# A change to a kernel

A Trainium2 kernel in raw Bass. Each change is traced through the code before it is run; then its result is given, and at the end why.

## The inputs

From the reference program:

~~~python
D_MODEL = 2048
BATCH = 1
SEQ = 256
DEPTH = 2
HEAD_DIM = 128
N_HEADS = D_MODEL // HEAD_DIM
BLOCK = 128
GRID_W = 64
ROW_WIN = 8
COL_WIN = 16
A_HEADS = N_HEADS // 2
B_HEADS = N_HEADS // 2
DIFF_QK_DIM = HEAD_DIM // 2
LAMBDA_INIT = 0.2
C_HEADS = N_HEADS // 2
C_PATTERNS = ((128, 1), (512, 4), (2048, 16))
C_GROUPS = len(C_PATTERNS)
D_HEADS = N_HEADS // 2
D_KV_HEADS = D_HEADS // 4
D_HALF_WINDOW = 128
ROPE_THETA = 500000.0
ROPE_FRACTION = 4
RMS_EPS = 1e-6
NEG_INF = -1e30
EVEN_IN_WIDTHS = (
    A_HEADS * HEAD_DIM, A_HEADS * HEAD_DIM, A_HEADS * HEAD_DIM, A_HEADS * HEAD_DIM,
    B_HEADS * 2 * DIFF_QK_DIM, B_HEADS * 2 * DIFF_QK_DIM, B_HEADS * HEAD_DIM, B_HEADS * HEAD_DIM,
)
EVEN_OUT = A_HEADS * HEAD_DIM + B_HEADS * HEAD_DIM
ODD_OUT = C_HEADS * HEAD_DIM + D_HEADS * HEAD_DIM
kernel_name = "hybrid_natten_diff_dilated_swa_encoder"
_drawn_inputs = setup_inputs
def setup_inputs(seed: int = 0) -> dict:
    key = jax.random.key(seed)
    ks = jax.random.split(key, 16)
    d = D_MODEL
    def nrm(k, shape, scale):
        return jax.random.normal(k, shape, jnp.float32) * scale
    even_in = sum(EVEN_IN_WIDTHS)
    odd_in = sum(ODD_IN_WIDTHS)
    return {
        "x": nrm(ks[0], (BATCH, SEQ, D_MODEL), 1.0),
        "l0_pre_g": 1.0 + nrm(ks[1], (d,), 0.05),
        "l0_w_in": nrm(ks[2], (d, even_in), d ** -0.5),
        "l0_rpb": nrm(ks[3], (A_HEADS, 2 * ROW_WIN - 1, 2 * COL_WIN - 1), 0.5),
        "l0_lam_q1": nrm(ks[4], (DIFF_QK_DIM,), 0.1),
        "l0_lam_k1": nrm(ks[5], (DIFF_QK_DIM,), 0.1),
        "l0_lam_q2": nrm(ks[6], (DIFF_QK_DIM,), 0.1),
        "l0_lam_k2": nrm(ks[7], (DIFF_QK_DIM,), 0.1),
        "l0_subln_g": 1.0 + nrm(ks[8], (HEAD_DIM,), 0.05),
        "l0_w_out": nrm(ks[9], (EVEN_OUT, d), EVEN_OUT ** -0.5),
        "l0_post_g": 1.0 + nrm(ks[10], (d,), 0.05),
        "l1_pre_g": 1.0 + nrm(ks[11], (d,), 0.05),
        "l1_w_in": nrm(ks[12], (d, odd_in), d ** -0.5),
        "l1_sink": nrm(ks[13], (D_HEADS,), 1.0),
        "l1_w_out": nrm(ks[14], (ODD_OUT, d), ODD_OUT ** -0.5),
        "l1_post_g": 1.0 + nrm(ks[15], (d,), 0.05),
    }
def setup_inputs(seed=0):
    import zlib
    import numpy as np
    out = dict(_drawn_inputs(seed))
    spreads = {}
    factors = {'l1_sink': 8.0}
    for name, (base, spread) in spreads.items():
        noise = np.random.default_rng([zlib.crc32(name.encode()), seed]).standard_normal(out[name].shape)
        drawn = base * np.exp(spread * noise) if base else spread * noise
        out[name] = jnp.asarray(drawn.astype(out[name].dtype))
    for name, factor in factors.items():
        out[name] = (out[name] * factor).astype(out[name].dtype)
    return out
~~~

## The kernel

This version passes the check below. Parts that the changes do not touch are left out, as marked.

~~~python
from contextlib import ExitStack
import numpy as np
import concourse.bass as bass
from concourse import mybir
ALU = mybir.AluOpType
ACT = mybir.ActivationFunctionType
AX_X = mybir.AxisListType.X
F32 = mybir.dt.float32
F32R = mybir.dt.float32r
P = 128
SEQ = 256
D_MODEL = 2048
NT = SEQ // P
KT = D_MODEL // P
NB = 512
CK = 4
CHUNKS = KT // CK
HEAD = 128
UH = NB // HEAD
BODY = 3 * CHUNKS
RAW = 4
SPLIT = 3
NEG = -1.0e30
EPS = 1e-6
OUT_BLOCKS = D_MODEL // NB
GRID_W = 64
ROWS = SEQ // GRID_W
RPB_R, RPB_C = 15, 31
SCALE = HEAD ** -0.5
SCALE_B = (HEAD // 2) ** -0.5
LAMBDA_INIT = 0.2
CREDIT = 1
CREDITED = ("o_full", "o_taken", "pt_full", "pt_ready", "probs_ready", "unit_done", "o_squared", "roped")
BODIES = (5, 8)
LAYER_CHUNKS = [n * BODY + CHUNKS + OUT_BLOCKS * CHUNKS for n in BODIES]
CHUNK0 = (0, LAYER_CHUNKS[0])
ALL_CHUNKS = sum(LAYER_CHUNKS)
OUT_ORDER = ([(0, c) for c in range(3)] + [(1, c) for c in range(3)] + [(0, 3), (1, 3)]
             + [(2, c) for c in range(4)] + [(3, c) for c in range(4)])
OUT_SET = (1, 2, 0, 1)
START = ((0, 0), (1, 0), (0, 1), (1, 1), (2, 0), (2, 1), (3, 0), (3, 1))
GATE_SLOTS = (0, 1, 3, 5)
TURN_SLOTS = (2, 4, 5, 7)
OUT_SLOTS = tuple(CHUNKS + OUT_ORDER.index((n, 3)) + 1 for n in range(OUT_BLOCKS - 1))
LAST = CHUNKS + len(OUT_ORDER) - 1
RS_WAITS = {(0, 0): 1, (0, 2): 2, (1, 0): 3}
HEADS = (16, 48)
UNITS = (4, 11)
PROJ0 = (0, 3 * BODIES[0] + 1)
PARTS = ((0, 0), (0, 1), (1, 0))
CONST_COLS = {}
# ... lines 52 to 56 left out
CONST_N = _at
class Unit:
    def __init__(self, kind, layer, body, index, step=0, mask=None):
        self.kind, self.layer, self.mask = kind, layer, mask
        self.step = step
        self.body = body + step
        self.index = index + step
        self.heads = 8 if kind == "D" else UH
    def head(self, j):
        return CREDIT + UH * self.index + j
    def plain(self, j):
        return UH * self.index + j - (2 * UH if self.layer else 0)
    def diff(self, j):
        return UH * self.index + j - 2 * UH
    def at(self, j):
        return 5 + 2 * j if self.kind == "D" else 5 + 4 * j
    def fills(self, h):
        if self.kind == "D":
            return {2: (0, 1), 3: (2, 3), 4: (4,)}.get(h, ())
        return {2: (0, 1), 4: (2, 3)}.get(h, ())
    def stages(self, h, *offsets):
        return [j for j in range(self.heads) if h - self.at(j) in offsets]
ATTENTION = [
    ("A", 0, 1, 0, 2, None), ("B", 0, 3, 2, 2, None),
    ("W", 1, 1, 4, 2, "mask_w"), ("G", 1, 3, 6, 2, "mask_g1"), ("G", 1, 5, 8, 2, "mask_g2"),
    ("D", 1, 7, 10, 1, "mask_d"),
]
def build(nc, weights, x_turned, x_nat, x_perm, consts, identity, pre_g, post_g, rpb, lam, subln, sink, out):
    with ExitStack() as ctx:
        def sb(name, shape, dt=F32):
            return ctx.enter_context(nc.sbuf_tensor(name, shape, dt))
        def sem(name):
            return ctx.enter_context(nc.semaphore(name))
        credit = sb("credit", [P, len(CREDITED)])
        raw = sb("raw", [P, RAW, CK * NB])
        w_hi = sb("w_hi", [P, SPLIT, CK * NB], F32R)
        w_lo = sb("w_lo", [P, SPLIT, CK * NB], F32R)
        act_hi = sb("act_hi", [P, KT, SEQ], F32R)
        act_lo = sb("act_lo", [P, KT, SEQ], F32R)
        unit = sb("unit", [P, 3, NT, NB])
        mix = sb("mix", [P, NT, D_MODEL])
        resid = sb("resid", [P, NT, D_MODEL])
        qT = [sb(f"qT_{part}", [P, UH * SEQ], F32R) for part in ("hi", "lo")]
        kT = [sb(f"kT_{part}", [P, UH * SEQ], F32R) for part in ("hi", "lo")]
        scores = sb("scores", [P, 2, NT * SEQ])
        probs = sb("probs", [P, 2, NT * SEQ])
        late_k = sb("late_k", [P, SEQ])
        pT = sb("pT", [P, 2 * SEQ])
        unit_out = sb("unit_out", [P, NT, NB])
        ident = sb("ident", [P, P])
        cst = sb("cst", [P, CONST_N])
        postg = sb("postg", [P, D_MODEL])
        preg = sb("preg", [P, 2, KT])
        rope_c = sb("rope_c", [P, 256])
        rope_s = sb("rope_s", [P, 256])
        lamv = sb("lamv", [P, 4, 64])
        lamp = sb("lamp", [P, 2, 64])
        lams = sb("lams", [P, 2])
        lame = sb("lame", [P, 2])
        neglam = sb("neglam", [P, 1])
        subg = sb("subg", [P, HEAD])
        sinkb = sb("sinkb", [P, 8])
        negsink = sb("negsink", [P, 8])
# ... lines 120 to 145 left out
        x_halves = [[postg[:, 0:1024], postg[:, 1024:]],
                    [v[:, :, :].rearrange("p a n -> p (a n)") for v in (scores, probs)]]
        bias_in = mix[:, :, :].rearrange("p t n -> p (t n)")
        bias_a = resid[:, :, :].rearrange("p t n -> p (t n)")
        scores_flat = scores[:, :, :].rearrange("p a n -> p (a n)")
        probs_flat = probs[:, :, :].rearrange("p a n -> p (a n)")
        unit_out_flat = unit_out[:, :, :].rearrange("p t n -> p (t n)")
        g_qT, g_kT = postg[:, 0:UH * SEQ], postg[:, UH * SEQ:]
        acc = [[ctx.enter_context(nc.psum_tensor(f"acc{s}_{t}", [P, NB], F32)) for t in range(NT)]
               for s in range(3)]
        bank = [ctx.enter_context(nc.psum_tensor(f"bank_{n}", [P, NB], F32)) for n in ("x", "y")]
        X, Y = bank
        names = ("ident_in consts_in preg_in vecs_in resid_in postg_in out_sent "
                 "nat_in first_in first_hi first_lo hi_ready lo_ready chunk_used tile_done proj_ready roped rope_a "
                 "turn_full turn_hi turn_taken qk_full qk_hi qk_ready "
                 "s_full masked maxed negm_ready probs_ready sink_ready "
                 "map0_full map1_full map0_max map1_max map0_neg map1_neg map0_exp map1_exp b_inv b_w b_scaled "
                 "pt_full pt_ready o_full o_squared o_taken unit_done "
                 "m_new m_diff m_exp m_wsum m_scaled "
                 "pre_sq pre_sum pre_var pre_std pre_rdy lam_p lam_s lam_e bias_rdy "
                 "y_sq y_scaled y_sum y_var y_std y_rdy "
                 "rs_v rs_s rs_rdy tanh_done gate_u gate_done").split()
        S = {n: sem(n) for n in names}
        x_in = [sem(f"x_in{h}") for h in range(2 * CHUNKS)]
        x_new = [sem(f"x_new{t}") for t in range(NT)]
        landed = [sem(f"landed{i}") for i in range(RAW)]
        bias_in_two = [sem(f"bias_in_two{i}") for i in range(UH)]
        def const(name):
            a, n = CONST_COLS[name]
            return cst[:, a:a + n]
        def loops(eng, layer):
            yield None, 0, 0
            for kind, lay, body, index, count, mask in ATTENTION:
                if lay != layer:
                    continue
                if count == 1:
                    yield Unit(kind, lay, body, index, 0, mask), body, 0
                else:
                    with eng.Fori(0, count) as i:
                        yield Unit(kind, lay, body, index, i, mask), body, i
        def qk_parts(u, f):
            if u.kind == "G" or u.kind == "D" and f in (2, 3):
                return None
            if u.kind == "D" and f == 4:
                return kT[0][:, 0:SEQ], kT[1][:, 0:SEQ], SEQ
            return *(v[:, f % 2 * NB:(f % 2 + 1) * NB] for v in (qT, kT)[f // 2]), NB
        block = ctx.enter_context(nc.Block())
        @block.sync
        def _(sp):
            def load_x(h):
                sp.dma_start(xT[:, 2 * h:2 * h + 2, :], x_turned[:, 2 * h:2 * h + 2, :]).then_inc(x_in[h], 16)
            for half in range(2):
                load_x(half)
                cols = slice(half * CK * NB // 2, (half + 1) * CK * NB // 2)
                sp.dma_start(raw[:, 0, cols], weights[0][:, cols]).then_inc((S["first_in"], landed[0])[half], 16)
            for c in range(1, RAW):
                sp.dma_start(raw[:, c, :], weights[c]).then_inc(landed[c], 16)
                load_x(2 * c)
                load_x(2 * c + 1)
            with sp.Fori(1, ALL_CHUNKS // RAW) as n:
                src = [sp.snap(n * RAW + r) for r in range(RAW)]
                free = [sp.snap(n * RAW + r - RAW + 1) for r in range(RAW)]
# ... lines 208 to 211 left out
            for t in range(NT):
                for n in range(OUT_BLOCKS):
                    cols = slice(n * NB, (n + 1) * NB)
                    sp.wait_ge(x_new[t], OUT_BLOCKS + n + 1)
                    sp.dma_start(out[t * P:(t + 1) * P, cols], resid[:, t, cols]).then_inc(S["out_sent"], 16)
            sp.wait_ge(S["out_sent"], 16 * NT * OUT_BLOCKS)
        @block.gpsimd
        def _(pool):
            for n, name in enumerate(CREDITED):
                pool.memset(credit[:, n:n + 1], 0.0).then_inc(S[name], CREDIT)
            pool.wait_ge(x_in[-1], 16)
            pool.dma_start(cst[:, :], consts).then_inc(S["consts_in"], 16)
            pool.dma_start(lamv[:, :, :].rearrange("p a b -> p (a b)"), lam.partition_broadcast(P)).then_inc(
                S["vecs_in"], 16)
            pool.dma_start(subg[:, :], subln.partition_broadcast(P)).then_inc(S["vecs_in"], 16)
            pool.dma_start(sinkb[:, :], sink.partition_broadcast(P)).then_inc(S["vecs_in"], 16)
            for h in range(8):
                for t in range(NT):
                    for half in range(2):
                        r = 2 * t + half
                        src = bass.AP(rpb.tensor, h * RPB_R * RPB_C + (7 - r) * RPB_C + 15 - (GRID_W - 1),
                                      [[1, GRID_W], [RPB_C, ROWS], [1, GRID_W]])
                        at = (h * NT + t) * SEQ
                        pool.dma_start(bias_in[half * 64:half * 64 + 64, at:at + SEQ].rearrange(
                            "p (j k) -> p j k", j=ROWS), src).then_inc(bias_in_two[h // 2], 16)
            pool.wait_ge(S["pre_sq"], NT)
            pool.dma_start(postg[:, :], post_g[0].partition_broadcast(P)).then_inc(S["postg_in"], 16)
            def rotate(u, k, blk, cols, group):
                width = group // 4
                groups = cols // group
                shape = [P, NT, groups, width]
                v = unit[:, blk, :, 0:cols].rearrange("p t (g c) -> p t g c", c=group)
                cos, sin = (const(f"{name}{u.layer}").rearrange("p (t c) -> p t c", t=NT).unsqueeze(2)
                            for name in ("cos", "sin"))
                rc, rs = (a[:, 0:NT * groups * width].rearrange("p (t g c) -> p t g c", t=NT, c=width)
                          for a in (rope_c, rope_s))
                h = width // 2
                idx = (slice(None),) * 3
                first, second, whole = idx + (slice(0, h),), idx + (slice(h, width),), idx + (slice(0, width),)
                count = 2 * (u.index - 2) + k
                pool.tensor_tensor(rc, v[whole], cos.to_broadcast(shape), ALU.mult).then_inc(S["rope_a"], 1)
                pool.tensor_tensor(rs[first], v[second], sin[first].to_broadcast(shape[:3] + [h]),
                                   ALU.mult).then_inc(S["rope_a"], 1)
                pool.tensor_tensor(rs[second], v[first], sin[second].to_broadcast(shape[:3] + [h]),
                                   ALU.mult).then_inc(S["rope_a"], 1)
                pool.wait_ge(S["rope_a"], 3 * count + 3)
                pool.tensor_tensor(v[whole], rc, rs, ALU.add).then_inc(S["roped"], 1)
            pool.wait_ge(S["consts_in"], 16)
            for layer in range(2):
                for u, _, _ in loops(pool, layer):
                    if u is None or u.kind == "A":
                        continue
                    turns = ((0, NB), (1, NB), (2, 2 * HEAD)) if u.kind == "D" else ((0, NB), (1, NB))
                    for k, (blk, cols) in enumerate(turns):
                        pool.wait_ge(S["proj_ready"], PROJ0[layer] + 3 * u.body - 2 + k)
                        pool.wait_ge(S["roped"], CREDIT + 2 * (u.index - 2) + k)
                        rotate(u, k, blk, cols, HEAD // 2 if layer == 0 else HEAD)
                if layer == 0:
                    pool.wait_ge(S["masked"], 2 * UH)
                    for t in range(NT):
                        pool.dma_start(resid[:, t, :], x_perm[t * P:(t + 1) * P, :]).then_inc(S["resid_in"], 16)
            pool.wait_ge(S["masked"], UH * 8)
            pool.dma_start(postg[:, :], post_g[1].partition_broadcast(P)).then_inc(S["postg_in"], 16)
        @block.tensor
        def _(pe):
            def products(g, buf, places, tiles, first, done=None, lower=None):
                if places[0] == (0, 0):
                    pe.wait_ge(S["lo_ready"], g + 1)
                terms = [(kk, t, act_hi, w) for kk, t in places for w in (w_hi, w_lo)]
                terms += [(kk, t, act_lo, w_hi) for kk, t in places]
                for n, (kk, t, a, w) in enumerate(terms):
                    if lower is not None and n == 2 * len(places):
                        pe.wait_ge(S["turn_taken"], lower)
                    kt = first + kk
                    m = nc.tensor.matmul(tiles[t][:, :], a[:, kt, t * P:(t + 1) * P], w[:, buf, kk * NB:(kk + 1) * NB],
                                         start=(kt == 0 and a is act_hi and w is w_hi),
                                         stop=(kt == KT - 1 and a is act_lo))
                if done is not None:
                    m.then_inc(done, 1)
            def half_chunk(g, buf, half, tiles, first, lower=None):
                products(g, buf, [(kk, t) for kk in (2 * half, 2 * half + 1) for t in range(NT)], tiles, first,
                         S["chunk_used"] if half == 1 else None, lower)
            def tile_chunk(g, buf, t, tiles, first, lower=None, first_done=None):
                products(g, buf, [(kk, t) for kk in range(CK)], tiles, first,
                         S["chunk_used"] if t == 1 else first_done, lower)
            def first_products(half):
                for a, w, sem_ready, count in ((act_hi, w_hi, ("first_hi", "hi_ready")[half], 1),
                                               (act_hi, w_lo, ("first_lo", "lo_ready")[half], 1),
                                               (act_lo, w_hi, "turn_taken", half + 1)):
                    pe.wait_ge(S[sem_ready], count)
                    for kt in (2 * half, 2 * half + 1):
                        for t in range(NT):
                            m = nc.tensor.matmul(acc[0][t][:, :], a[:, kt, t * P:(t + 1) * P],
                                                 w[:, 0, kt * NB:(kt + 1) * NB],
                                                 start=(kt == 0 and a is act_hi and w is w_hi), stop=False)
                if half == 1:
                    m.then_inc(S["chunk_used"], 1)
            def turn(f, srcs):
                if f >= 2:
                    pe.wait_ge(S["turn_taken"], f - 1)
                for n, src in enumerate(srcs):
                    m = nc.tensor.transpose(bank[f % 2][:, n * P:(n + 1) * P], src, ident[:, :])
                m.then_inc(S["turn_full"], 1)
            def turn_x(k):
                c, t = START[k]
                pe.wait_ge(x_new[t], c + 1)
                turn(16 + k, [resid[:, t, kt * P:(kt + 1) * P] for kt in range(c * CK, (c + 1) * CK)])
            def turn_mix(layer, c, f):
                if f == 0:
                    pe.wait_ge(S["gate_done"], 4 * layer + c + 1)
                k = 2 * c + f
                turn(16 * layer + 8 + k,
                     [mix[:, t, kt * P:(kt + 1) * P] for kt in (2 * k, 2 * k + 1) for t in range(NT)])
            def qk_fills(u, fills):
                for f in fills:
# ... lines 327 to 337 left out
                    if f >= 2:
                        pe.wait_ge(S["qk_ready"], 4 * u.index + f - 1)
                    if u.kind == "A":
                        pe.wait_ge(S["proj_ready"], PROJ0[0] + 3 * (u.body - 1) + need)
                    else:
                        pe.wait_ge(S["roped"], CREDIT + 2 * (u.index - 2) + need)
                    for n, (h, t) in enumerate(((h0, 0), (h0, 1), (h0 + 1, 0), (h0 + 1, 1))):
                        m = nc.tensor.transpose(bank[f % 2][:, n * P:(n + 1) * P],
                                                unit[:, blk, t, h * HEAD:(h + 1) * HEAD], ident[:, :])
                    m.then_inc(S["qk_full"], 1)
            def score(u, j):
                jk = j // UH if u.kind == "D" else j
                pe.wait_ge(S["qk_ready"], 4 * u.index + (5 if u.kind == "D" else 4))
                if j > 0:
                    pe.wait_ge(S["masked"], u.plain(j))
                for t in range(NT):
                    keys, cols = ((slice(jk * SEQ + t * P, jk * SEQ + (t + 1) * P), slice(t * P, (t + 1) * P))
                                  if u.kind == "G" else
                                  (slice(jk * SEQ, (jk + 1) * SEQ), slice(t * SEQ, (t + 1) * SEQ)))
                    mine = slice(j % UH * SEQ + t * P, j % UH * SEQ + (t + 1) * P)
                    if u.kind == "G":
                        m = nc.tensor.matmul(Y[:, cols], g_qT[:, mine], g_kT[:, keys], start=True, stop=True)
                        continue
                    if j >= UH:
                        m = nc.tensor.matmul(Y[:, cols], unit_out_flat[:, mine], late_k[:, :], start=True, stop=True)
                        continue
                    for n, (a, b) in enumerate(PARTS):
                        m = nc.tensor.matmul(Y[:, cols], qT[a][:, mine], kT[b][:, keys],
                                             start=(n == 0), stop=(n == len(PARTS) - 1))
                m.then_inc(S["s_full"], 1)
            def score_map(u, j, c):
                if c == 0:
                    pe.wait_ge(S["qk_ready"], 4 * u.index + 4)
                    if j > 0:
                        pe.wait_ge(S["map0_exp"], u.diff(j))
                else:
                    if j > 0:
                        pe.wait_ge(S["o_taken"], u.head(j))
                rows = slice(64 * c, 64 * c + 64)
                for t in range(NT):
                    for n, (a, b) in enumerate(PARTS):
                        m = nc.tensor.matmul((Y, X)[c][:, t * SEQ:(t + 1) * SEQ],
                                             qT[a][rows, j * SEQ + t * P:j * SEQ + (t + 1) * P],
                                             kT[b][rows, j * SEQ:(j + 1) * SEQ], start=(n == 0), stop=(n == len(PARTS) - 1))
                m.then_inc(S[f"map{c}_full"], 1)
            def turn_probs(u, j):
                p = probs[:, j % 2, :]
                pe.wait_ge(S["probs_ready"], u.head(j) + 1)
                if j > 0:
                    pe.wait_ge(S["o_taken"], u.head(j))
                for t in range(NT):
                    for k in range(1 if u.kind == "G" else NT):
                        w, at = (P, t * P) if u.kind == "G" else (SEQ, k * SEQ + t * P)
                        m = nc.tensor.transpose(X[:, at:at + P], p[:, t * w + k * P:t * w + (k + 1) * P], ident[:, :])
                m.then_inc(S["pt_full"], 1)
            def weigh(u, j):
                pe.wait_ge(S["pt_ready"], u.head(j) + 1)
                if j == 0:
                    pe.wait_ge(S["proj_ready"], PROJ0[u.layer] + 3 * u.body)
                col = 2 * HEAD + (j // UH) * HEAD if u.kind == "D" else j * HEAD
                for t in range(NT):
                    if u.kind == "G":
                        m = nc.tensor.matmul(X[:, t * P:(t + 1) * P], pT[:, t * P:(t + 1) * P],
                                             unit[:, 2, t, col:col + HEAD], start=True, stop=True)
                    else:
                        for k in range(NT):
                            m = nc.tensor.matmul(X[:, t * P:(t + 1) * P], pT[:, k * SEQ + t * P:k * SEQ + (t + 1) * P],
                                                 unit[:, 2, k, col:col + HEAD], start=(k == 0), stop=(k == NT - 1))
                m.then_inc(S["o_full"], 1)
            def attention(u, h):
                if u is None:
                    return
                qk_fills(u, u.fills(h))
                for j in u.stages(h, 4):
                    weigh(u, j)
                for j in u.stages(h, 0):
                    if u.kind == "B":
                        score_map(u, j, 0)
                    else:
                        score(u, j)
                if u.kind == "B":
                    for j in u.stages(h, 1):
                        score_map(u, j, 1)
                for j in u.stages(h, 3):
                    turn_probs(u, j)
            for layer in range(2):
# ... lines 424 to 449 left out
                B = BODIES[layer]
# ... lines 451 to 477 left out
        def _(act):
            def split_hi(at, i=0):
                if at >= ALL_CHUNKS:
                    return
                if at == 0:
                    act.wait_ge(S["first_in"], 16)
                    nc.scalar.activation(w_hi[:, 0, 0:CK * NB // 2], raw[:, 0, 0:CK * NB // 2], ACT.Copy).then_inc(
                        S["first_hi"], 1)
                    act.wait_ge(landed[0], 16)
                    nc.scalar.activation(w_hi[:, 0, CK * NB // 2:], raw[:, 0, CK * NB // 2:], ACT.Copy).then_inc(
                        S["hi_ready"], 1)
                    return
                act.wait_ge(landed[at % RAW], 16 * (at // RAW + 1) + (16 * BODY // RAW) * i)
                if at >= SPLIT:
                    act.wait_ge(S["chunk_used"], at + BODY * i - SPLIT + 1)
                nc.scalar.activation(w_hi[:, at % SPLIT, :], raw[:, at % RAW, :], ACT.Copy).then_inc(S["hi_ready"], 1)
            def take(chunks, blk, dst):
                act.wait_ge(S["chunk_used"], chunks)
                for t in range(NT):
                    m = nc.scalar.activation(dst[:, t, :], acc[blk][t][:, :], ACT.Copy, scale=pre_r[:, t:t + 1])
                m.then_inc(S["proj_ready"], 1)
            def exps(u, j):
# ... lines 500 to 506 left out
                for t in range(NT):
                    m = nc.scalar.activation(probs[:, j % 2, t * w:(t + 1) * w], scores[:, j % 2, t * w:(t + 1) * w],
                                             ACT.Exp, bias=negm[:, 2 * j + t:2 * j + t + 1],
                                             accum_out=usum[:, 2 * j + t:2 * j + t + 1])
                m.then_inc(S["probs_ready"], 1)
                if u.kind == "D":
                    nc.scalar.activation(sinke[:, 2 * j:2 * j + 2], negm[:, 2 * j:2 * j + 2], ACT.Exp,
                                         bias=sinkb[:, j:j + 1]).then_inc(S["sink_ready"], 1)
            def exps_map(u, j, c):
                act.wait_ge(S[f"map{c}_neg"], u.diff(j) + 1)
                act.wait_ge(S["probs_ready"], u.head(j))
                for t in range(NT):
                    m = nc.scalar.activation(scores[:, c, t * SEQ:(t + 1) * SEQ], bank[1 - c][:, t * SEQ:(t + 1) * SEQ],
                                             ACT.Exp, bias=bneg[:, c, t:t + 1], scale=SCALE_B,
                                             accum_out=bsum[:, c, t:t + 1])
                m.then_inc(S[f"map{c}_exp"], 1)
            def take_qk(u, f):
                parts = qk_parts(u, f)
                if parts is None:
                    return
                act.wait_ge(S["qk_full"], 4 * u.index + f + 1)
                hi, _, n = parts
                nc.scalar.activation(hi, bank[f % 2][:, 0:n], ACT.Copy).then_inc(S["qk_hi"], 1)
            def attention(u, h):
                if u is None:
                    return
                for f in u.fills(h):
                    take_qk(u, f)
                if u.kind == "B":
                    for j in u.stages(h, 4):
                        act.wait_ge(S["o_full"], u.head(j) + 1)
                        act.wait_ge(S["o_squared"], CREDIT + u.diff(j))
                        if j == 0:
                            act.wait_ge(S["unit_done"], CREDIT + u.index)
                        for t in range(NT):
                            m = nc.scalar.activation(X[:, (NT + t) * P:(NT + t + 1) * P], X[:, t * P:(t + 1) * P], ACT.Square,
                                                     accum_out=usum[:, 2 * j + t:2 * j + t + 1])
                        m.then_inc(S["o_squared"], 1)
                    for j in u.stages(h, 1):
                        exps_map(u, j, 0)
                        exps_map(u, j, 1)
                else:
                    for j in u.stages(h, 1):
                        exps(u, j)
                if u.kind == "G" and h == 2 * BODY - 1:
                    act.wait_ge(S["m_diff"], u.index - 5)
                    nc.scalar.activation(wexp[:, :, :], dexp[:, :, :], ACT.Exp).then_inc(S["m_exp"], 1)
            def turned(f, layer):
                if f < 8:
                    act.wait_ge(x_in[f], 16)
                    for kt in (2 * f, 2 * f + 1):
                        m = nc.scalar.activation(act_hi[:, kt, :], xT[:, kt, :], ACT.Copy, scale=preg[:, 0, kt:kt + 1])
                    m.then_inc(S["turn_hi"], 1)
                    return
                act.wait_ge(S["turn_full"], f + 1 - 8)
                if 16 <= f < 24:
                    c, t = START[f - 16]
                    for kk in range(CK):
                        kt = c * CK + kk
                        m = nc.scalar.activation(act_hi[:, kt, t * P:(t + 1) * P], bank[f % 2][:, kk * P:(kk + 1) * P],
                                                 ACT.Copy, scale=preg[:, 1, kt:kt + 1])
# ... lines 568 to 578 left out
            def pre_squares(layer, t):
                if layer == 1 and t == 0:
                    act.wait_ge(S["gate_done"], CHUNKS)
                    for tile in range(NT):
                        act.wait_ge(x_new[tile], OUT_BLOCKS)
# ... lines 584 to 598 left out
            for layer in range(2):
# ... lines 600 to 636 left out
                def out_squares(n, t, sem_done, count):
                    act.wait_ge(sem_done, count)
                    if t == 0:
                        act.wait_ge(S["y_sq"], NT * (OUT_BLOCKS * layer + n))
                    nc.scalar.activation(probs[:, t, :], acc[OUT_SET[n]][t][:, :], ACT.Square,
                                         accum_out=y_ss[:, t, n:n + 1]).then_inc(S["y_sq"], 1)
                def out_root(t):
                    act.wait_ge(S["y_var"], NT * layer + t + 1)
                    nc.scalar.activation(std[:, t:t + 1], var[:, t:t + 1], ACT.Sqrt).then_inc(S["y_std"], 1)
                for s in range(CHUNKS + len(OUT_ORDER)):
                    if s == 0:
                        act.wait_ge(S["o_full"], CREDIT + HEADS[layer])
                        take(g0, 2, unit[:, 2, :, :])
                        if layer == 0:
                            act.wait_ge(S["rs_v"], 1)
                            nc.scalar.activation(bstd[:, :], row_sum[:, 16:32], ACT.Sqrt).then_inc(S["rs_s"], 1)
                    if s == CHUNKS:
                        take(g0 + CHUNKS, 0, unit_out)
# ... lines 655 to 665 left out
                    if s in GATE_SLOTS:
# ... lines 667 to 669 left out
                        else:
                            act.wait_ge(S["gate_u"], CHUNKS * layer + c)
                        src = unit_out_flat if c == 3 else unit[:, c, :, :].rearrange("p t n -> p (t n)")
                        if c >= 2:
                            act.wait_ge(S["proj_ready"], PROJ0[layer] + 3 * BODIES[layer] + c - 2)
                        nc.scalar.activation(scores_flat, src, ACT.Tanh, scale=0.5).then_inc(S["tanh_done"], 1)
                    if s < CHUNKS + len(OUT_ORDER):
                        split_hi(g0 + s + 2)
# ... lines 678 to 682 left out
        def _(dve):
            def split_lo(at, i=0):
                if at >= ALL_CHUNKS:
                    return
                if at == 0:
                    for n, (sem_hi, sem_lo) in enumerate((("first_hi", "first_lo"), ("hi_ready", "lo_ready"))):
                        cols = slice(n * CK * NB // 2, (n + 1) * CK * NB // 2)
                        dve.wait_ge(S[sem_hi], 1)
                        nc.vector.tensor_tensor(w_lo[:, 0, cols], raw[:, 0, cols], w_hi[:, 0, cols].bitcast(F32),
                                                ALU.subtract).then_inc(S[sem_lo], 1)
                    return
                dve.wait_ge(S["hi_ready"], at + BODY * i + 1)
                nc.vector.tensor_tensor(w_lo[:, at % SPLIT, :], raw[:, at % RAW, :],
                                        w_hi[:, at % SPLIT, :].bitcast(F32), ALU.subtract).then_inc(S["lo_ready"], 1)
            def turned(f, layer):
                dve.wait_ge(S["turn_hi"], f + 1)
                if f < 8:
                    for kt in (2 * f, 2 * f + 1):
                        m = nc.vector.scalar_tensor_tensor(act_lo[:, kt, :], xT[:, kt, :], preg[:, 0, kt:kt + 1],
                                                           act_hi[:, kt, :].bitcast(F32), ALU.mult, ALU.subtract)
                    m.then_inc(S["turn_taken"], 1)
                    return
                if 16 <= f < 24:
                    c, t = START[f - 16]
                    tile = slice(t * P, (t + 1) * P)
                    for kk in range(CK):
                        kt = c * CK + kk
                        m = nc.vector.scalar_tensor_tensor(act_lo[:, kt, tile], bank[f % 2][:, kk * P:(kk + 1) * P],
                                                           preg[:, 1, kt:kt + 1], act_hi[:, kt, tile].bitcast(F32),
                                                           ALU.mult, ALU.subtract)
                    m.then_inc(S["turn_taken"], 1)
                    return
                for n in range(2):
                    kt = 2 * (f % 8) + n
                    src, hi, lo = bank[f % 2][:, n * SEQ:(n + 1) * SEQ], act_hi[:, kt, :].bitcast(F32), act_lo[:, kt, :]
                    if layer == 0:
                        m = nc.vector.tensor_tensor(lo.rearrange("p (c b a) -> p c b a", c=4, b=4),
                                                    src.rearrange("p (a b c) -> p c b a", b=4, c=4),
                                                    hi.rearrange("p (c b a) -> p c b a", c=4, b=4), ALU.subtract)
                    else:
                        m = nc.vector.tensor_tensor(lo, src, hi, ALU.subtract)
                m.then_inc(S["turn_taken"], 1)
            def take_qk(u, f):
                parts = qk_parts(u, f)
                if parts is None:
                    tile = unit_out_flat if u.kind == "D" else (g_qT, g_kT)[f // 2]
                    dve.wait_ge(S["qk_full"], 4 * u.index + f + 1)
                    nc.vector.tensor_copy(tile[:, f % 2 * NB:(f % 2 + 1) * NB], bank[f % 2][:, :]).then_inc(
                        S["qk_ready"], 1)
                    return
                hi, lo, n = parts
                before = 4 * u.index if u.kind != "D" else 4 * (u.index - 4)
                dve.wait_ge(S["qk_hi"], before + (3 if f == 4 else f + 1))
                if f == 4:
                    nc.vector.tensor_copy(late_k[:, :], bank[0][:, n:2 * n])
                nc.vector.tensor_tensor(lo, bank[f % 2][:, 0:n], hi.bitcast(F32), ALU.subtract).then_inc(S["qk_ready"], 1)
            def mask_and_max(u, j):
                w = P if u.kind == "G" else SEQ
                dve.wait_ge(S["s_full"], u.plain(j) + 1)
                if u.kind == "A" and j == 0:
                    dve.wait_ge(S["bias_rdy"], UH)
                dve.wait_ge(S["probs_ready"], u.head(j) - 1 if j else u.head(0))
                dst = scores[:, j % 2, 0:NT * w]
                if u.kind == "G":
                    for t in range(NT):
                        m = nc.vector.scalar_tensor_tensor(dst[:, t * P:(t + 1) * P], Y[:, t * P:(t + 1) * P], SCALE,
                                                           const(u.mask), ALU.mult, ALU.add)
                else:
                    if u.kind == "A":
                        add = bias_a[:, bass.ds((UH * u.step + j) * NT * SEQ, NT * SEQ)]
                    else:
                        add = const(u.mask)
                    m = nc.vector.scalar_tensor_tensor(dst, Y[:, :], SCALE, add, ALU.mult, ALU.add)
                m.then_inc(S["masked"], 1)
                two = slice(2 * j, 2 * j + 2)
                dve.wait_ge(S["masked"], u.plain(j) + 1)
                nc.vector.reduce_max(rmax[:, two], dst.rearrange("p (t n) -> p t n", t=NT), AX_X).then_inc(S["maxed"], 1)
                dve.wait_ge(S["maxed"], u.plain(j) + 1)
# ... lines 761 to 765 left out
            def max_map(u, j, c):
                dve.wait_ge(S[f"map{c}_full"], u.diff(j) + 1)
                nc.vector.reduce_max(bmax[:, c, :], bank[1 - c][:, :].rearrange("p (t n) -> p t n", t=NT),
                                     AX_X).then_inc(S[f"map{c}_max"], 1)
                dve.wait_ge(S[f"map{c}_max"], u.diff(j) + 1)
                nc.vector.tensor_scalar(bneg[:, c, :], bmax[:, c, :], -SCALE_B, None, ALU.mult).then_inc(
                    S[f"map{c}_neg"], 1)
# ... lines 773 to 791 left out
            def take_pT(u, j):
                dve.wait_ge(S["pt_full"], u.head(j) + 1)
                dve.wait_ge(S["o_full"], u.head(j))
                n = SEQ if u.kind == "G" else 2 * SEQ
                nc.vector.tensor_copy(pT[:, 0:n], X[:, 0:n]).then_inc(S["pt_ready"], 1)
# ... lines 797 to 813 left out
            def close(u):
# ... lines 815 to 824 left out
                else:
# ... lines 826 to 830 left out
                    nc.vector.tensor_tensor(dexp[:, 0, :], newneg[:, :], old_neg, ALU.subtract)
                    nc.vector.tensor_tensor(dexp[:, 1, :], newneg[:, :], negm[:, 0:8], ALU.subtract).then_inc(S["m_diff"], 1)
                    dve.wait_ge(S["m_diff"], n + 1)
                    nc.vector.tensor_scalar(old_neg, newneg[:, :], 1.0, None, ALU.mult)
                    dve.wait_ge(S["m_exp"], n + 1)
                    nc.vector.tensor_tensor(wsum[:, :], usum[:, 0:8], wexp[:, 1, :], ALU.mult)
                    nc.vector.tensor_tensor(total, total, wexp[:, 0, :], ALU.mult).then_inc(S["m_wsum"], 1)
                    dve.wait_ge(S["o_taken"], u.head(UH))
                    for t in range(NT):
                        old = mix[:, t, bass.ds(NB * u.step, NB)].rearrange("p (h d) -> p h d", h=UH)
# ... lines 841 to 853 left out
            def attention(u, h):
                if u is None:
                    return
                for f in u.fills(h):
                    take_qk(u, f)
                for j in u.stages(h, 4):
                    take_out(u, j)
                if u.kind == "B":
                    for j in u.stages(h, 0):
                        max_map(u, j, 0)
                    for j in u.stages(h, 1):
                        max_map(u, j, 1)
                    for j in u.stages(h, 2):
                        combine(u, j)
                else:
                    for j in u.stages(h, 0):
                        mask_and_max(u, j)
                for j in u.stages(h, 3):
                    take_pT(u, j)
                if h == 2 * BODY - 1:
                    close(u)
            def gate(layer, c):
                n = CHUNKS * layer + c
                src = unit_out_flat if c == 3 else unit[:, c, :, :].rearrange("p t n -> p (t n)")
                dve.wait_ge(S["tanh_done"], n + 1)
                if n:
                    dve.wait_ge(S["gate_done"], n)
                nc.vector.scalar_tensor_tensor(probs_flat, scores_flat, 1.0, src, ALU.add, ALU.mult).then_inc(S["gate_u"], 1)
                dve.wait_ge(S["gate_u"], n + 1)
                if (layer, c) in RS_WAITS:
                    dve.wait_ge(S["rs_rdy"], RS_WAITS[layer, c])
                for t in range(NT):
                    for hh in range(UH):
                        o = mix[:, t, c * NB + hh * HEAD:c * NB + (hh + 1) * HEAD]
                        k = 8 * c + 2 * hh + t
                        m = nc.vector.scalar_tensor_tensor(o, o, row_scale[:, k:k + 1],
                                                           probs[:, t, hh * HEAD:(hh + 1) * HEAD], ALU.mult, ALU.mult)
                m.then_inc(S["gate_done"], 1)
            def scale_out(layer, n, t):
                dve.wait_ge(S["y_sq"], NT * (OUT_BLOCKS * layer + n) + t + 1)
                return nc.vector.tensor_tensor(mix[:, t, n * NB:(n + 1) * NB], acc[OUT_SET[n]][t][:, :],
                                               postg[:, n * NB:(n + 1) * NB], ALU.mult)
            def post_norm(layer, t):
                count, one = NT * layer + t + 1, slice(t, t + 1)
                dve.wait_ge(S["y_sq"], NT * (OUT_BLOCKS * layer + OUT_BLOCKS - 1) + t + 1)
                nc.vector.reduce_sum(ss[:, one], y_ss[:, t, :], AX_X).then_inc(S["y_sum"], 1)
                dve.wait_ge(S["y_sum"], count)
                nc.vector.tensor_scalar(var[:, one], ss[:, one], 1.0 / D_MODEL, EPS, ALU.mult,
                                        ALU.add).then_inc(S["y_var"], 1)
                m = scale_out(layer, OUT_BLOCKS - 1, t)
                if t == NT - 1:
                    m.then_inc(S["y_scaled"], 1)
                dve.wait_ge(S["y_std"], count)
                nc.vector.reciprocal(post_r[:, one], std[:, one]).then_inc(S["y_rdy"], 1)
            def new_x(layer, t, blocks):
                dve.wait_ge(S["y_rdy"], NT * layer + t + 1)
                if layer == 0:
                    dve.wait_ge(S["resid_in"], 16 * NT)
                for n in blocks:
                    cols = slice(n * NB, (n + 1) * NB)
                    nc.vector.scalar_tensor_tensor(resid[:, t, cols], mix[:, t, cols], post_r[:, t:t + 1],
                                                   resid[:, t, cols], ALU.mult, ALU.add).then_inc(x_new[t], 1)
            def small_things():
                dve.wait_ge(S["vecs_in"], 16 * 3)
                lv = lamv[:, :, :].rearrange("p (a b) n -> p a b n", a=2)
                nc.vector.tensor_tensor(lamp[:, :, :], lv[:, :, 0, :], lv[:, :, 1, :], ALU.mult).then_inc(S["lam_p"], 1)
                dve.wait_ge(S["lam_p"], 1)
                nc.vector.reduce_sum(lams[:, :], lamp[:, :, :], AX_X).then_inc(S["lam_s"], 1)
                nc.vector.tensor_scalar(negsink[:, :], sinkb[:, :], -1.0, None, ALU.mult)
                dve.wait_ge(S["lam_e"], 1)
                nc.vector.scalar_tensor_tensor(neglam[:, :], lame[:, 1:2], -LAMBDA_INIT, lame[:, 0:1], ALU.add,
                                               ALU.subtract)
            turned(0, 0)
            for layer in range(2):
# ... lines 928 to 968 left out
                for s in range(CHUNKS + len(OUT_ORDER)):
                    if s == 0:
# ... lines 971 to 973 left out
                        if layer == 0:
                            up = (0.5 * (1.0 - LAMBDA_INIT)) ** -2
                            m = nc.vector.tensor_scalar(row_sum[:, 16:32], row_sum[:, 16:32], up / HEAD, up * EPS,
                                                        ALU.mult, ALU.add)
                        m.then_inc(S["rs_v"], 1)
                        dve.wait_ge(S["rs_v"], layer + 1)
                        nc.vector.reciprocal(row_scale[:, 0:n], row_sum[:, 0:n]).then_inc(S["rs_rdy"], 1)
                    if s == 2 and layer == 0:
                        dve.wait_ge(S["rs_s"], 1)
                        nc.vector.reciprocal(row_scale[:, 16:32], bstd[:, :]).then_inc(S["rs_rdy"], 1)
                    if s in OUT_SLOTS:
                        n = OUT_SLOTS.index(s)
# ... lines 986 to 1014 left out
    def window(half):
        q = tok.reshape(NT, P).T
        ok = np.abs(q[:, :, None] - tok[None, None]) <= half
        return np.where(ok, f(0), f(NEG)).reshape(P, NT * SEQ)
# ... lines 1019 to 1021 left out
    for layer, (half, order) in enumerate(((8, np.arange(SEQ)), (16, tok))):
# ... lines 1023 to 1028 left out
def token_order():
    return np.arange(SEQ).reshape(16, 4, 4).transpose(2, 1, 0).reshape(-1)
def in_blocks():
    a = [[base + 512 * u for base in (0, 1024, 2048)] for u in range(2)]
    b = [[base + 512 * u for base in (4096, 5120, 6144)] for u in range(2)]
    first = sum(a + b, []) + [3072, 3584, 7168, 7680]
    c = [[base + 1024 * g + 512 * u for base in (0, 3072, 6144)] for g in range(3) for u in range(2)]
    second = sum(c, []) + [10240, 10752, 11264] + [9216, 9728, 11776, 12288]
    return first, second
def pack_weights(w_ins, w_outs):
    packed = np.empty((ALL_CHUNKS, P, CK, NB), np.float32)
    g = 0
    for w_in, w_out, starts in zip(w_ins, w_outs, in_blocks()):
        places = [(w_in, s, c) for s in starts for c in range(CHUNKS)]
        places += [(w_out, n * NB, c) for n, c in OUT_ORDER]
        for w, s, c in places:
            packed[g] = w[c * CK * P:(c + 1) * CK * P, s:s + NB].reshape(CK, P, NB).transpose(1, 0, 2)
            g += 1
    return packed.reshape(ALL_CHUNKS, P, CK * NB)
def kernel(**inputs):
# ... lines 1049 to 1051 left out
    order = token_order()
    rows = x["x"].reshape(SEQ, D_MODEL)
# ... lines 1054 to 1070 left out
    args = [nc.dram_tensor(k, v.shape, mybir.dt.from_np(v.dtype), kind="ExternalInput").ap() for k, v in arrays.items()]
    out = nc.dram_tensor("out_0", (SEQ, D_MODEL), F32, kind="ExternalOutput").ap()
# ... lines 1073 to 1078 left out
~~~

## The check

Each version is built for the chip and then run in the instruction-level simulator with its race detector on. The run must end, and the outputs must be finite and agree with the reference within bounds. A version can fail by a data race, a semaphore race, a deadlock, NaN or inf, wrong values, a read of memory that it has not written, or a refusal by the build. The simulator fills memory that was never written with NaN and refuses most reads of bytes that still belong to an earlier tile.

## Change 1, to the kernel above

~~~diff
--- before.py
+++ after.py
@@ -277,6 +277,21 @@
             def products(g, buf, places, tiles, first, done=None, lower=None):
                 if places[0] == (0, 0):
                     pe.wait_ge(S["lo_ready"], g + 1)
+                if lower is None and places[0][1] != places[-1][1]:
+                    kks = sorted({kk for kk, _ in places})
+                    order = [(kk, act_hi, w) for kk in kks for w in (w_hi, w_lo)] + [(kk, act_lo, w_hi) for kk in kks]
+                    for turn_no in range(NT):
+                        for kk, a, w in order:
+                            kt = first + kk
+                            for rg in range(2):
+                                rows, t = slice(64 * rg, 64 * rg + 64), turn_no ^ rg
+                                m = nc.tensor.matmul(
+                                    tiles[t][:, :], a[rows, kt, t * P:(t + 1) * P], w[rows, buf, kk * NB:(kk + 1) * NB],
+                                    start=(turn_no == 0 and kt == 0 and a is act_hi and w is w_hi),
+                                    stop=(turn_no == 1 and kt == KT - 1 and a is act_lo))
+                    if done is not None:
+                        m.then_inc(done, 1)
+                    return
                 terms = [(kk, t, act_hi, w) for kk, t in places for w in (w_hi, w_lo)]
                 terms += [(kk, t, act_lo, w_hi) for kk, t in places]
                 for n, (kk, t, a, w) in enumerate(terms):
~~~

### Trace

1. The diff has one hunk, inside `products` on the tensor queue. After the `lo_ready` wait it adds a branch taken when `lower is None and places[0][1] != places[-1][1]`. The branch slices `act_hi`, `act_lo`, `w_hi` and `w_lo` into partitions 0-63 and 64-127. It writes `tiles[0]` and `tiles[1]` (one PSUM bank each, `[P, NB]` F32 = 2 KiB), sets `start`/`stop` anew, attaches `done` to the last matmul and returns. No buffer or semaphore is added.

2. Which calls take the branch? `half_chunk` builds `[(kk, t) for kk in (2 * half, 2 * half + 1) for t in range(NT)]`, so the first t is 0 and the last is 1; without `lower` it enters. `tile_chunk` has a single t, so it stays on the old path, and `first_products` does not call `products`. The call sites in the tensor engine's layer loop are left out, so the number of entries is not visible. `half_chunk` has no purpose other than to be called there, and its `lower=None` default is the ordinary form.

3. Are the sums complete? For half 0 with `first` = 0, kks = [0, 1] and `order` has (0,hi,w_hi), (0,hi,w_lo), (1,hi,w_hi), (1,hi,w_lo), (0,lo,w_hi), (1,lo,w_hi).
Turn 0: rg 0 (rows 0-63) goes to tile 0 and rg 1 (rows 64-127) to tile 1. Turn 1: rg 0 goes to tile 1 and rg 1 to tile 0.
Each tile thus gets both row halves of all six terms: 2 × 6 × 2 = 24 matmuls where there were 12 full-height ones. The column slice of `a` follows t, so no activation tile is mixed up. The algebra is right.

4. Does `start` clear a bank twice, or never? It holds only for turn_no 0, kt 0, hi × w_hi, which is the first matmul into tile 0 (rg 0) and the first into tile 1 (rg 1). Turn 1 has it false, so its products add to what turn 0 left. The outputs are 128 partitions by 512 columns, so each clear covers its whole bank. `stop` comes in turn 1 on kt = 15 with `act_lo`, the last product of each tile. Accumulation flags close.

5. Are the operands legal? Both start at partition 0 or both at 64, with K = 64, F32R, N = 512. `score_map` already issues `qT[a][rows, ...]` against `kT[b][rows, ...]` with `rows = slice(64 * c, 64 * c + 64)` in the same dtype. Both start partitions belong to the allowed set 0/32/64/96. The output starts at partition 0. Nothing to refuse here.

6. Are the inputs ready and released properly? The `lo_ready` wait stays ahead of the branch, and half 1 relies on it for the same chunk as before. `chunk_used` is raised by the last matmul, once per chunk. The Trainium skill's TensorE page states that matmuls start and end in pc order, even when packed in row tiles, so one increment on the last covers all 24. Counts for `split_hi` and `take` are unchanged.

7. Can two row groups write one bank at once? Within a turn, consecutive matmuls are (rows 0-63, tile 0) and (rows 64-127, tile 1), again and again. The two row tiles use different banks: `acc{s}_0` and `acc{s}_1`. The XOR in `turn_no ^ rg` gives exactly that, so the interior of a turn is clean.

8. The turn boundary needs separate tracing. Matmul 11 of the call (turn 0, last term, rg 0) writes tile 0 from rows 0-63. Matmul 12 (rg 1) writes tile 1 from rows 64-127. Matmul 13 (turn 1, first term, rg 0) writes **tile 1** from rows 0-63. Matmul 14 (rg 1) writes tile 0 from rows 64-127.
So 12 and 13 are adjacent, occupy different row groups, and target the same bank over all four quadrants. Likewise 11 (rows 0-63) and 14 (rows 64-127) share tile 0.

9. Does queue order separate 12 from 13? There is no `wait_ge` between turns, and `done` is attached only to matmul 24. In-order start and completion does not mean one ends before the next begins: that TensorE page gives a spacing of about 4 ns between starts of matmuls in distinct row groups, against roughly 200 ns or more for N = 512. The PSUM page says that different row tiles may not access the same bank at the same time, that software must synchronise them, and that such writes were measured to raise a collision. Accumulation order therefore gives no protection here.

10. Does the call boundary repeat it? Half 0 ends with matmul 24 (turn 1, rg 1): rows 64-127 into tile 0. Half 1 of the same chunk has `places[0] = (2, 0)`, so it skips the `lo_ready` wait; if it follows directly, it opens with rows 0-63 into tile 0. That is the same pairing again, subject to the left-out calls. The turn boundary inside one call needs no such condition.

11. Did the passing code have this pairing? In `score_map`, `(Y, X)[c]` ties rows 0-63 to Y and rows 64-127 to X, so two 64-row tiles never meet in one bank. Its full-height matmuls occupy every row group and cannot run beside one another as row tiles. The hazard is new.

12. Weighing: sums, flags, operands, readiness and counts all hold, and no cycle of waits is added. The remaining fault is in steps 8 and 9: two unsynchronised PE writes from different row tiles into one accumulator bank, on every entry to the branch. A race detector that follows row tiles should stop at the first such boundary. If it treats all PE writes as ordered, the version would give right values and pass. The forecast is a data race in the form of a PSUM bank conflict.

Verdict before the run: it fails with a data race (chance of passing: 30 in 100).

### Result

The version failed with a data race.

~~~text
PsumBankConflict: PSUM bank conflict (core 0): PE WRITE(acc1_1) and the earlier PE WRITE(acc1_1) both use PSUM bank 3, partitions 0-31, and nothing orders them: the earlier instruction is PE instruction #108 and engine PE is only synchronized with PE instructions through #48. PSUM collision: two Tensor Engine matmuls from different row tiles (stationary operands at SBUF partitions 64 and 0, tiling mode 64x128) write the same PSUM bank quadrant (partitions 0-127 and 0-127) without ordering. The PE array runs different row tiles of one tiling mode concurrently; on trn2 this is NRT error 1004 (PSUM_COLLISION) at 4 or more fp32 columns per matmul and silently wrong sums at 1-2 columns.
Prior Instruction I-521 :  PE Matmult out=[dt.float32@acc1_1_set:[[512, 128], [1, 512]]] in=[dt.float32r@w_hi_set+395776:[[6144, 64], [1, 512]], dt.float32r@act_lo_set+262528:[[4096, 64], [1, 128]]] start_tensor_calc=False stop_tensor_calc=False tile_size=(64, 128) tile_position=(64, 0) 
Current Instruction I-522 :  PE Matmult out=[dt.float32@acc1_1_set:[[512, 128], [1, 512]]] in=[dt.float32r@w_hi_set+2048:[[6144, 64], [1, 512]], dt.float32r@act_hi_set+128:[[4096, 64], [1, 128]]] start_tensor_calc=False stop_tensor_calc=False tile_size=(64, 128) tile_position=(0, 0) 
~~~

## Trying a fix

Step 8 found it: PE instruction #108 is its matmul 12 (rows 64-127), I-522 its matmul 13 (rows 0-63), both into acc1_1, bank 3. The repair must order each swap by a matmul's completion; step 10's call boundary can keep one pairing instead.

~~~diff
--- before.py
+++ after.py
@@ -157,5 +157,5 @@
         X, Y = bank
         names = ("ident_in consts_in preg_in vecs_in resid_in postg_in out_sent "
-                 "nat_in first_in first_hi first_lo hi_ready lo_ready chunk_used tile_done proj_ready roped rope_a "
+                 "nat_in first_in first_hi first_lo hi_ready lo_ready chunk_used rows_done tile_done proj_ready roped rope_a "
                  "turn_full turn_hi turn_taken qk_full qk_hi qk_ready "
                  "s_full masked maxed negm_ready probs_ready sink_ready "
@@ -281,9 +281,13 @@
                     kks = sorted({kk for kk, _ in places})
                     order = [(kk, act_hi, w) for kk in kks for w in (w_hi, w_lo)] + [(kk, act_lo, w_hi) for kk in kks]
+                    half = places[0][0] // 2
                     for turn_no in range(NT):
+                        if turn_no == 1:
+                            m.then_inc(S["rows_done"], 1)
+                            pe.wait_ge(S["rows_done"], 2 * g + half + 1)
                         for kk, a, w in order:
                             kt = first + kk
                             for rg in range(2):
-                                rows, t = slice(64 * rg, 64 * rg + 64), turn_no ^ rg
+                                rows, t = slice(64 * rg, 64 * rg + 64), turn_no ^ rg ^ half
                                 m = nc.tensor.matmul(
                                     tiles[t][:, :], a[rows, kt, t * P:(t + 1) * P], w[rows, buf, kk * NB:(kk + 1) * NB],
@@ -302,4 +306,6 @@
                                          start=(kt == 0 and a is act_hi and w is w_hi),
                                          stop=(kt == KT - 1 and a is act_lo))
+                    if n == 0:
+                        m.then_inc(S["rows_done"], 1)
                 if done is not None:
                     m.then_inc(done, 1)
@@ -320,4 +326,6 @@
                                                  w[:, 0, kt * NB:(kt + 1) * NB],
                                                  start=(kt == 0 and a is act_hi and w is w_hi), stop=False)
+                    if a is act_hi and w is w_lo:
+                        m.then_inc(S["rows_done"], 1)
                 if half == 1:
                     m.then_inc(S["chunk_used"], 1)
~~~

The wait on `rows_done` holds each swap until turn 0 completes. XOR with `half` keeps the pairing across halves and chunks. Every products call and each half of `first_products` adds one, so the target is `2 * g + half + 1`. The risk is in left-out calls: if they issue chunks out of order, or use `products` otherwise, the count deadlocks or passes early. Mixed full-height and row-tiled calls are a smaller risk. Printed counts favour passing. Chance of passing: 76 in 100.

The patched version passed the check.

The run confirms that the wait on `rows_done` and the kept pairing end the conflict; the patched version was not run on a chip. The patch cures the fault and keeps the row tiles within a turn, giving up overlap across each swap. The target `2 * g + half + 1` guesses that the left-out lines issue chunks in order, two calls each. No run tested the XOR with `half` alone. The printed code shows no other place to mend.

## Why change 1 failed

The deciding rule is in the message and in the Trainium skill's PSUM page: different row tiles may not write one bank at the same time, and software must order them. Before the change, full-height products occupied one row tile, so queue order was enough. A chip would be harmed: the page records error 1004 measured for such writes at 4 or more fp32 columns, and these have 512. This kernel on a chip: not run.

The trace in hindsight. Step 8 decided it, and step 9 correctly refused to take queue order as separation.

The result settles two doubts. Step 2 could not see the call sites, which are left out; the printed pair shows that the branch is entered. Step 12 left open that the checker might treat all PE writes as ordered; it follows row tiles.

Step 10's second pairing, at the boundary between two halves, rests on left-out calls and is not named by the message. The patched version avoids it where the halves follow in order: half 1 opens with the pairing on which half 0 ended. Step 11's account of `(Y, X)[c]` holds.

To carry over. When a change splits matmuls into row tiles that alternate between PSUM banks, check the pair at every point where the alternation flips, such as the last matmul of one turn and the first of the next. Two different row tiles of one tiling mode writing one bank in the same 32-partition quadrant there need a real wait or an explicit drain, because in-order issue and completion on the tensor engine do not stop them overlapping.
